# A change to a kernel

A Trainium2 kernel in Tile. Each change is traced through the code before it is run; then its result is given, and at the end why.

## The inputs

From the reference program:

~~~python
D_MODEL = 1024
BATCH = 1
SEQ = 512
DEPTH = 1
RET_HEADS = 4
RET_DK = 128
RET_DV = 256
RET_CHUNK = 128
ROPE_BASE = 10000.0
MOBA_HEADS = 8
MOBA_DH = 64
MOBA_BLOCK = 256
MOBA_TOPK = 3
MOBA_QBLOCK = 64
FFN_HIDDEN = ((8 * D_MODEL + 3 * 256 - 1) // (3 * 256)) * 256
RET_QK = RET_HEADS * RET_DK
RET_V = RET_HEADS * RET_DV
MOBA_W = MOBA_HEADS * MOBA_DH
IN_SPLITS = (RET_QK, RET_QK, RET_V, RET_V, MOBA_W, MOBA_W, MOBA_W, D_MODEL, D_MODEL)
IN_COLS = sum(IN_SPLITS)
RMS_EPS = 1e-6
GN_EPS = 1e-5
NEG = -1e30
kernel_name = "hybrid_retention_moba_block"
_drawn_inputs = setup_inputs
def setup_inputs(seed: int = 0) -> dict:
    key = jax.random.key(seed)
    ks = jax.random.split(key, 12)
    def w(k, shape, fan_in):
        return jax.random.normal(k, shape, jnp.float32) * fan_in ** -0.5
    def gain(k, shape):
        return 1.0 + 0.02 * jax.random.normal(k, shape, jnp.float32)
    return {
        "x": jax.random.normal(ks[0], (BATCH, SEQ, D_MODEL), jnp.float32),
        "norm1_w": gain(ks[1], (DEPTH, D_MODEL)),
        "w_in": w(ks[2], (DEPTH, D_MODEL, IN_COLS), D_MODEL),
        "q_norm_w": gain(ks[3], (DEPTH, MOBA_DH)),
        "k_norm_w": gain(ks[4], (DEPTH, MOBA_DH)),
        "w_ret_out": w(ks[5], (DEPTH, RET_V, D_MODEL), RET_V),
        "w_moba_out": w(ks[6], (DEPTH, MOBA_W, D_MODEL), MOBA_W),
        "w_o": w(ks[7], (DEPTH, D_MODEL, D_MODEL), D_MODEL),
        "norm2_w": gain(ks[8], (DEPTH, D_MODEL)),
        "w_ffn_gate": w(ks[9], (DEPTH, D_MODEL, FFN_HIDDEN), D_MODEL),
        "w_ffn_up": w(ks[10], (DEPTH, D_MODEL, FFN_HIDDEN), D_MODEL),
        "w_ffn_down": w(ks[11], (DEPTH, FFN_HIDDEN, D_MODEL), FFN_HIDDEN),
    }
def setup_inputs(seed=0):
    import zlib
    import numpy as np
    out = dict(_drawn_inputs(seed))
    spreads = {}
    factors = {'norm1_w': 3.57, 'q_norm_w': 8.0, 'k_norm_w': 8.0, 'norm2_w': 4.235}
    for name, (base, spread) in spreads.items():
        noise = np.random.default_rng([zlib.crc32(name.encode()), seed]).standard_normal(out[name].shape)
        drawn = base * np.exp(spread * noise) if base else spread * noise
        out[name] = __import__('jax').numpy.asarray(drawn.astype(out[name].dtype))
    for name, factor in factors.items():
        out[name] = (out[name] * factor).astype(out[name].dtype)
    return out
~~~

## The kernel

This version passes the check below.

~~~python
from contextlib import ExitStack
import numpy as np
import concourse.bass as bass
import concourse.tile as tile
from concourse import mybir
from concourse._compat import with_exitstack
F32 = mybir.dt.float32
F32R = mybir.dt.float32r
BF = mybir.dt.bfloat16
AF = mybir.ActivationFunctionType
ALU = mybir.AluOpType
AX = mybir.AxisListType
P = 128
S = 512
D = 1024
KT = D // P
NT = S // P
RH = 4
RDK = 128
RDV = 256
MH = 8
MDH = 64
FH = 2816
FT = FH // P
RMS_EPS = 1e-6
GN_EPS = 1e-5
NEG = -1e30
C_RQ, C_RK, C_RV, C_RG, C_MQ, C_MK, C_MV, C_GA, C_GB = np.cumsum(
    [0, 512, 512, 1024, 1024, 512, 512, 512, 1024]).tolist()
PAIRS = 47
SINGLES = 5
AHEAD = (3, 4)
FAHEAD = (4, 6)
STARTERS = 2
EXTRA = 0
ORDER = (("rg", 0), ("rk", 0), ("rv", 0), ("gb", 0), ("rk", 1), ("rv", 1), ("rg", 1), ("gb", 1), ("b", 0), ("b", 1), ("ga", 0), ("a", 0), ("ga", 1), ("a", 1))
WRQ = (0, 0)
RLAG = (1, 2, 3)
SLAG = (1, 1, 1)
ROT = 1
LATE = 1
RNORM = 4
QKS = 4
RGATE = (2, 0)
SUMS = 2
ATT = (3, 5)
NLAG = 1
OAHEAD = (4, 6)
SLACK = 1000
MARGIN = 0
LLAG = 1
CHUNKS = (6, 8, 8)
LEADS = {6: 4, 8: 3}
K_ID, K_ONE, K_NEG, K_TRI, K_GM, K_GN, K_COS, K_SIN = 0, 128, 256, 384, 512, 528, 544, 1056
K_ALL = 1568
V_N1, V_N2, V_Q, V_K = 0, 8, 16, 17
V_ALL = 18
def weight_plan():
    units = []
    def feat(blocks):
        assert len(blocks) % 16 == 0
        for i in range(0, len(blocks), 16):
            units.append(("F", blocks[i:i + 16]))
    def group(name, col, kts):
        return [(name, k * P, col) for k in range(kts)]
    def wino(name1, col1, name2, col2):
        quarters = ((name1, col1, 0), (name2, col2, 0), (name2, col2, 4), (name1, col1, 4))
        units.append(("W", [(n, (k0 + k) * P, c + i * P) for n, c, k0 in quarters for i in (0, 1) for k in range(4)]))
    units += [("M", (C_MQ, 0)), ("M", (C_MQ, 4)), ("M", (C_MK, 0)), ("M", (C_MK, 4)), ("X", C_MV)]
    for name, i in ORDER:
        if name == "rg":
            units.append(("X", C_RG + 512 * i))
        elif name == "rv":
            units.append(("X", C_RV + 512 * i))
        elif name == "rk" and WRQ[i]:
            wino("w_in", C_RQ + 256 * i, "w_in", C_RK + 256 * i)
        elif name == "rk":
            feat(sum([group("w_in", c + (2 * i + h) * P, KT) for h in (0, 1) for c in (C_RQ, C_RK)], []))
        elif name == "a":
            feat(sum([group("w_ret_out", (4 * i + ct) * P, KT) for ct in range(4)], []))
        elif name == "b":
            feat(sum([group("w_moba_out", (4 * i + ct) * P, 4) for ct in range(4)], []))
        else:
            c = {"ga": C_GA, "gb": C_GB}[name] + 512 * i
            wino("w_in", c + 256, "w_in", c)
    feat(sum([group("w_o", ct * P, KT) for ct in range(KT)], []))
    for c in range(len(CHUNKS)):
        for f in chunk_tiles(c)[::2]:
            wino("w_ffn_gate", f * P, "w_ffn_up", f * P)
        feat([("w_ffn_down", f * P, ct * P) for ct, f in down_order(c) if ct is not None])
    return units
def chunk_tiles(c):
    return range(sum(CHUNKS[:c]), sum(CHUNKS[:c + 1]))
def down_order(c):
    fs = list(chunk_tiles(c))
    lead = LEADS[len(fs)]
    order = [(0, f) for f in fs[:2]] + [(None, None)] + [(0, f) for f in fs[2:-2]] + [(None, None)]
    order += [(ct, f) for ct in range(1, lead) for f in fs[:-2]]
    order += [(ct, f) for ct in range(lead) for f in fs[-2:]]
    return order + [(ct, f) for ct in range(lead, KT) for f in fs]
WFIRST, WLAST = ("B11", "B21", "T1", "B22", "T2"), ("T3", "T4")
WLOAD = {"B11": 0, "B21": 3, "B22": 2}
WNEXT = {"B11": ("T1", 1), "B22": ("T3", 1), "T2": ("T4", 3), "T1": ("T2", None)}
@with_exitstack
def hybrid_block(ctx: ExitStack, tc: tile.TileContext, wall, xin, cin, out):
    nc = tc.nc
    plan = weight_plan()
    NU = len(plan)
    cp = ctx.enter_context(tc.tile_pool(name="consts", bufs=1))
    sp = ctx.enter_context(tc.tile_pool(name="acts", bufs=SINGLES))
    bp = ctx.enter_context(tc.tile_pool(name="pairs", bufs=PAIRS))
    tp = ctx.enter_context(tc.tile_pool(name="small", bufs=2))
    dp = ctx.enter_context(tc.tile_pool(name="spill", bufs=1, space=bass.MemoryType.DRAM))
    pp = ctx.enter_context(tc.tile_pool(name="psum", bufs=8, space=bass.MemoryType.PSUM))
    ctx.enter_context(tc.manual_schedule())
    def act(name, dt=F32):
        return sp.tile([P, 512], dt, name=name, tag="a")
    def big(name, dt=F32):
        return bp.tile([P, 1024], dt, name=name, tag="b")
    def halves(name, dt=F32):
        t = big(name, dt)
        return t[:, :512], t[:, 512:]
    def small(name, n, bufs=2):
        return tp.tile([P, n], F32, name=name, tag=name, bufs=bufs)
    uid = [0]
    def nm(s):
        uid[0] += 1
        return f"{s}_{uid[0]}"
    def main_ps():
        return pp.tile([P, 512], F32, name=nm("pm"), tag="bank")
    def side_ps():
        return pp.tile([P, 512], F32, name=nm("ps"), tag="bank")
    A = nc.scalar
    load = {"pe": 0.0, "dve": 0.0}
    class Paced:
        def __init__(self, engine, cost):
            self.engine, self.cost = engine, cost
        def __getattr__(self, name):
            f = getattr(self.engine, name)
            def call(out, *args, **kw):
                self.cost(max(x.free_size() for x in (out, *args) if hasattr(x, "free_size")))
                return f(out, *args, **kw)
            return call
    def dve_cost(n):
        load["dve"] += 70 + 1.08 * n
    def pe_cost(n):
        load["pe"] += max(n, 128) * 0.42
    V, T = Paced(nc.vector, dve_cost), Paced(nc.tensor, pe_cost)
    class Piece:
        def __init__(self, high, low, hlag, llag):
            self.high, self.low, self.h, self.l = high, low, None, None
            self.hlag, self.llag, self.age = hlag, hlag + llag, 0
            self.due()
        def due(self):
            if self.h is None and self.age >= self.hlag:
                self.h = self.high()
            if self.l is None and self.age >= self.llag:
                self.l = self.low(self.h)
            return self.l is not None
        def step(self):
            self.age += 1
            return self.due()
        def finish(self):
            while not self.step():
                pass
        def __getitem__(self, idx):
            self.finish()
            return self.h[idx], self.l[idx]
    later_q = []
    def later(n, f):
        later_q.append([n, f])
    def later_step():
        for e in later_q:
            e[0] -= 1
        while any(e[0] <= 0 for e in later_q):
            e = next(e for e in later_q if e[0] <= 0)
            later_q.remove(e)
            e[1]()
    raw, chunk_of = {}, {}
    pieces = {}
    porder, loads = [], []
    chunk, over = 0, []
    for u, (kind, _) in enumerate(plan):
        w = kind in "WX"
        chunk_of[u] = chunk
        loads += [(u, q, chunk + c) for q, c in (WLOAD.items() if w else ((i, i) for i in range(2)))]
        chunk += 4 if w else 2
        if w:
            mine = [(u, q) for q in WFIRST]
            porder += mine[:1] + over[:1] + mine[1:3] + (over[1:] + mine[3:] if over else mine[:2:-1])
            over = [(u, q) for q in WLAST]
        else:
            porder += over + [(u, q) for q in range(2)] * (u >= STARTERS)
            over = []
    wstate = {"next": 0, "live": 0, "cap": AHEAD, "load": 0}
    wwait = []
    def load_w(parts=1):
        if wstate["load"] >= len(loads):
            return []
        u, q, c = loads[wstate["load"]]
        wstate["load"] += 1
        t = raw[u, q] = big(f"raw{u}_{q}")
        n = 1024 // parts
        def part(i):
            s = slice(i * n, (i + 1) * n)
            nc.sync.dma_start(t[:, s], wall[c, :, s])
        return [lambda i=i: part(i) for i in range(parts)]
    def used(r):
        u, q = r
        if q == "B22" and (u, "T2") not in made:
            return
        t = raw.pop(r)
        if q not in WNEXT:
            for f in load_w():
                f()
            return
        q, c = WNEXT[q]
        if c is None:
            V.tensor_tensor(t, t, raw[u, "B22"], ALU.add)
            made.add((u, q))
            if (u, "B22") in split_w:
                used((u, "B22"))
        else:
            nc.gpsimd.dma_start(t, wall[chunk_of[u] + c], accum_op=ALU.add)
        raw[u, q] = t
    made, split_w = set(), set()
    def piece_emit():
        u, q = r = porder[wstate["next"]]
        wstate["next"] += 1
        wstate["live"] += 1
        src = raw[r]
        def high():
            h = big(f"wh{u}_{q}", F32R)
            A.copy(h, src)
            return h
        def low(h):
            l = big(f"wl{u}_{q}", F32R)
            V.tensor_tensor(l, src, h.bitcast(F32), ALU.subtract)
            split_w.add(r)
            used(r)
            return l
        p = Piece(high, low, 0, LLAG)
        pieces[u, q] = p
        wwait.append(p)
    def ready(u, q):
        return (u, q) in raw and (q != "T1" or (u, "B22") in raw)
    def advance(n):
        later_step()
        for p in list(wwait):
            if p.step():
                wwait.remove(p)
        load["dve"] = max(load["dve"], load["pe"] - SLACK)
        for _ in range(n):
            if wstate["next"] < len(porder) and ready(*porder[wstate["next"]]) and (
                    wstate["live"] < wstate["cap"][0] or (
                    wstate["live"] < wstate["cap"][1] and load["dve"] < load["pe"] - MARGIN)):
                piece_emit()
    def piece(u, q):
        while (u, q) not in pieces:
            for p in list(wwait):
                if p.step():
                    wwait.remove(p)
            if ready(*porder[wstate["next"]]):
                piece_emit()
        return pieces[u, q]
    def piece_done(u, q):
        wstate["live"] -= 1
        del pieces[u, q]
    def blk(u, i, n=1):
        q, j = divmod(i, 8)
        return piece(u, q)[:, j * P:(j + n) * P]
    def mm3(ps, st, mv, start, stop, skip=False):
        (sh, sl), (mh, ml) = st, mv
        T.matmul(ps, lhsT=sh, rhs=mh, start=start, stop=False, skip_group_check=skip)
        T.matmul(ps, lhsT=sh, rhs=ml, start=False, stop=False, skip_group_check=skip)
        T.matmul(ps, lhsT=sl, rhs=mh, start=False, stop=stop, skip_group_check=skip)
    waiting = []
    def settle():
        for p in list(waiting):
            if p.step():
                waiting.remove(p)
    def split(name, src, scale=None, lag=0):
        lows = []
        def high():
            h, l = halves(name, F32R)
            lows.append(l)
            if scale is None:
                A.copy(h, src)
            else:
                A.activation(h, src, AF.Copy, scale=scale)
            return h
        def low(h):
            l = lows[0]
            if scale is None:
                V.tensor_tensor(l, src, h.bitcast(F32), ALU.subtract)
            else:
                V.scalar_tensor_tensor(l, src, scale, h.bitcast(F32), ALU.mult, ALU.subtract)
            return l
        p = Piece(high, low, lag, SLAG[2])
        waiting.append(p)
        return p
    def rsqrt(name, v, n, bufs=2):
        s = small(name + "_s", n)
        y = small(name + "_y", n, bufs)
        t = small(name + "_t", n)
        A.activation(s, v, AF.Sqrt)
        V.reciprocal(y, s)
        V.tensor_tensor(t, y, y, ALU.mult)
        V.tensor_tensor(t, t, v, ALU.mult)
        V.tensor_scalar(t, t, -0.5, 1.5, ALU.mult, ALU.add)
        V.tensor_tensor(y, y, t, ALU.mult)
        return y
    warm = cp.tile([P, 1], F32, name="warm")
    V.memset(warm, 1.0)
    A.activation(warm, warm, AF.Sqrt)
    vec = cp.tile([P, V_ALL], F32, name="vec")
    cst = cp.tile([P, K_COS], F32, name="cst")
    xv, xt, first = big("xv"), {}, []
    xt[0] = xv[:, V_ALL:V_ALL + S]
    for k in range(0, KT, 2):
        xt[k + 1], xt[k + 2] = halves(f"x{k}")
        first += load_w(2)
    nc.sync.dma_start(xv[:, :V_ALL + S], xin[:, :V_ALL + S])
    first[0]()
    for k in range(1, KT):
        nc.sync.dma_start(xt[k], xin[:, V_ALL + k * S:V_ALL + (k + 1) * S])
        first[k]()
    nc.sync.dma_start(cst[:, :K_TRI], cin[:, :K_TRI])
    nc.sync.dma_start(cst[:, K_TRI:], cin[:, K_TRI:K_COS])
    cs = big("cs")
    nc.sync.dma_start(cs, cin[:, K_COS:K_ALL])
    cosT, sinT = cs[:, :512], cs[:, 512:]
    ident = cst[:, K_ID:K_ID + P]
    tri = cst[:, K_TRI:K_TRI + P]
    ones = cst[:, K_ONE:K_ONE + P]
    def two(x):
        return x.rearrange("p (u c) -> p u c", u=2)
    class Wino:
        def __init__(self, name):
            self.name, self.m, self.src = name, {}, {}
        def put(self, m, k, src, scale=None):
            if k % 2 == 0:
                self.m[m, k // 2] = halves(f"{self.name}{m}{k}", F32R)
            h, l = (x[:, (k % 2) * 256:(k % 2) * 256 + 256] for x in self.m[m, k // 2])
            if scale is None:
                A.copy(h, src)
            else:
                src, x = src
                A.activation(h, x, AF.Copy, scale=scale)
            return lambda: V.tensor_tensor(l, src, h.bitcast(F32), ALU.subtract)
        def add(self, k, f):
            lo, hi = slice(0, 256), slice(256, 512)
            if k < 4:
                self.src[k] = f
                s = act(nm("ws"))
                V.tensor_tensor(s[:, lo], f[:, lo], f[:, hi], ALU.subtract)
                a = self.put("S3", k, s[:, lo])
                b = self.put("A11", k, f[:, lo])
                a()
                b()
            else:
                k -= 4
                g = self.src.pop(k)
                s, s4 = act(nm("ws")), act(nm("ws"))
                V.tensor_tensor(s[:, lo], f[:, hi], g[:, hi], ALU.subtract)
                a = self.put("S1", k, s[:, lo])
                V.scalar_tensor_tensor(s[:, hi], s[:, lo], -1.0, g[:, lo], ALU.mult, ALU.subtract)
                b = self.put("S2", k, s[:, hi])
                a()
                V.scalar_tensor_tensor(s4[:, lo], s[:, hi], -1.0, f[:, lo], ALU.mult, ALU.subtract)
                a = self.put("A12", k, f[:, lo])
                b()
                b = self.put("S4", k, s4[:, lo])
                a()
                a = self.put("A22", k, f[:, hi])
                b()
                a()
        def sums(self, f):
            lo, hi = ([x[:, :, c:c + 256] for x in f] for c in (0, 256))
            s = {}
            def step(m, j, a, b):
                def go():
                    t = s[m, j] = act(nm("ws"))
                    if isinstance(a, str):
                        V.scalar_tensor_tensor(two(t), two(s[a, j]), -1.0, b, ALU.mult, ALU.subtract)
                    else:
                        V.tensor_tensor(two(t), a, b, ALU.subtract)
                    h, l = self.m[m, j] = halves(f"{self.name}{m}{j}", F32R)
                    A.copy(h, t)
                    return lambda: V.tensor_tensor(l, t, h.bitcast(F32), ALU.subtract)
                return go
            todo = [step("S1", j, hi[j + 2], hi[j]) for j in (0, 1)]
            todo += [step("S2", j, "S1", lo[j]) for j in (0, 1)]
            todo += [step("S4", j, "S2", lo[j + 2]) for j in (0, 1)]
            todo += [step("S3", j, lo[j], hi[j]) for j in (0, 1)]
            return todo
        def __call__(self, m, k):
            c = slice((k % 2) * 256, (k % 2) * 256 + 256)
            return tuple(x[:, c] for x in self.m[m, k // 2])
    hW, mw, hf = Wino("h"), {}, {}
    acc1 = act("acc1")
    for k in range(KT):
        if k % 2 == 0:
            hf[k // 2] = big(f"hf{k}")
        f = two(hf[k // 2])[:, k % 2]
        n1 = xv[:, V_N1 + k:V_N1 + k + 1]
        V.tensor_scalar(f, xt[k], n1, None, ALU.mult)
        c = slice(k % 2 * 512, k % 2 * 512 + 512)
        if k % 2 == 0:
            wh, wl = big(f"mh{k}", F32R), big(f"ml{k}", F32R)
        w = raw[k // 4, k // 2 % 2][:, c]
        m = ("A11", "A21") if k < 4 else ("A12", "A22")
        lows = [hW.put(m[0], k % 4, (f[:, :256], xt[k][:, :256]), n1)]
        A.copy(wh[:, c], w)
        lows.append(hW.put(m[1], k % 4, (f[:, 256:], xt[k][:, 256:]), n1))
        lows[0]()
        V.tensor_tensor(wl[:, c], w, wh[:, c].bitcast(F32), ALU.subtract)
        lows[1]()
        mw[k] = (wh[:, c], wl[:, c])
        if k % 2 == 1:
            used((k // 4, k // 2 % 2))
        if k == 0:
            A.activation(acc1, xt[k], AF.Square)
        else:
            sq = act(nm("sq"))
            A.activation(sq, xt[k], AF.Square)
            V.tensor_tensor(acc1, acc1, sq, ALU.add)
    V.tensor_copy(vec, xv[:, :V_ALL])
    sums = hW.sums([two(hf[j]) for j in range(4)])
    identb = cp.tile([P, P], BF, name="identb")
    negb = cp.tile([P, P], BF, name="negb")
    def row_factor(name, accs):
        ps = side_ps()
        for t in range(NT):
            for i, a in enumerate(accs):
                T.matmul(ps[:, 2 * t:2 * t + 2], lhsT=a[:, t * P:(t + 1) * P], rhs=ones[:, 0:2],
                         start=i == 0, stop=i == len(accs) - 1)
        v = small(name + "_v", NT)
        V.tensor_scalar(v, ps[:, 0:2 * NT].rearrange("p (t c) -> p t c", c=2)[:, :, 0], 1.0 / D, RMS_EPS,
                        ALU.mult, ALU.add)
        return rsqrt(name, v, NT, 1)
    def row_bcast(name, r, then=None):
        dg = []
        def diag():
            for t in range(NT):
                d = tp.tile([P, P], F32, name=nm("dg"), tag="dg", bufs=4)
                V.tensor_scalar(d, ident, st[r][:, t:t + 1], None, ALU.mult)
                dg.append(d)
        def spread():
            ps = side_ps()
            for t in range(NT):
                T.matmul(ps[:, t * P:(t + 1) * P], lhsT=ones, rhs=dg[t], start=True, stop=True)
            st[name] = act(name)
            A.copy(st[name], ps)
            if then:
                then()
        return [diag, None, spread]
    st = {}
    bg = []
    def run_bg(n):
        for _ in range(n):
            if bg:
                f = bg.pop(0)
                if f:
                    f()
            settle()
    cur = [0]
    def tok_double(mov, evac):
        pss = [main_ps() for _ in range(NT)]
        lows = []
        for k in range(KT):
            for t in range(NT):
                m = ("A11", "A21", "A12", "A22")[k // 4 * 2 + t // 2]
                mm3(pss[t], tuple(x[:, t % 2 * P:t % 2 * P + P] for x in hW(m, k % 4)), mov(k), k == 0, k == KT - 1)
            advance(1)
            for l in lows:
                l()
            lows = [sums.pop(0)() for _ in range(SUMS) if sums and k < KT - 1 and cur[0]]
            run_bg(1)
        for t in range(NT):
            evac(t, pss[t])
        cur[0] += 2
    wpend = []
    def feat_blocks(blocks, nbg=1):
        pos = 0
        banks = {}
        for b in blocks:
            if callable(b):
                b()
                continue
            g, moving, first, last, evac = b
            if first:
                banks[g] = main_ps()
            u = cur[0] + pos // 16
            mv = moving()
            if isinstance(mv, list):
                for i, m in enumerate(mv):
                    mm3(banks[g][:, i * 256:(i + 1) * 256], blk(u, pos % 16), m, first and i == 0, last, True)
            else:
                mm3(banks[g], blk(u, pos % 16), mv, first, last)
            pos += 1
            if pos % 4 == 0:
                if pos % 8 == 0:
                    piece_done(u, (pos - 1) % 16 // 8)
                advance(1)
            elif pos % 2 == 0:
                later_step()
            if last:
                evac(banks.pop(g))
            if pos % 4 == 0:
                run_bg(nbg)
        assert pos % 16 == 0
        cur[0] += pos // 16
    def feat_section(groups, nbg=1):
        feat_blocks([(i, lambda k=k, m=m: m(k), k == 0, k == n - 1, e)
                     for i, (n, m, e) in enumerate(groups) for k in range(n)], nbg)
    wpend = []
    def wino_finish():
        if wpend:
            wpend.pop(0)()
    def wino_prod(w, u, bank, m, q, start, stop, out):
        pc = piece(u, q)
        tok = plan[u][0] == "X"
        for i in (0, 1):
            for k in range(4):
                if tok:
                    st, mv = tuple(x[:, i * P:(i + 1) * P] for x in w(m, k)), pc[:, k * 256:(k + 1) * 256]
                else:
                    st, mv = pc[:, (4 * i + k) * P:(4 * i + k + 1) * P], w(m, k)
                mm3(bank[:, i * 256:(i + 1) * 256], st, mv, start and i == k == 0, stop and k == 3, True)
            if i == 1:
                piece_done(u, q)
            advance(1)
            if i == 1:
                later(1, lambda: out(bank))
            run_bg(1)
    def wino_unit(w, ev):
        u = cur[0]
        cur[0] += 1
        X = main_ps()
        wino_prod(w, u, X, "A11", "B11", True, False, ev.p1)
        wino_finish()
        Z = main_ps()
        wino_prod(w, u, Z, "A12", "B21", True, True, ev.c11)
        Y = main_ps()
        wino_prod(w, u, Y, "S1", "T1", True, False, ev.p5)
        def second():
            wino_prod(w, u, Y, "S4", "B22", False, True, ev.c12 if alone else lambda y: None)
        def both(x):
            ev.u2(x)
            if not alone:
                later(1, lambda: ev.c12(Y))
        alone = not wpend
        wino_finish()
        if not alone:
            second()
        wino_prod(w, u, X, "S2", "T2", False, False, both)
        if alone:
            second()
        assert not wpend
        wpend.append(lambda: wino_prod(w, u, X, "S3", "T3", False, False, ev.c22))
        wpend.append(lambda: wino_prod(w, u, X, "A22", "T4", False, True, ev.c21))
    class Quarters:
        def __init__(self, out):
            self.out, self.a, self.b = out, big(nm("qa")), big(nm("qb"))
        def p1(self, x):
            A.copy(self.a[:, :512], x)
        def p5(self, y):
            A.activation(self.a[:, 512:], y, AF.Copy, scale=-1.0)
        def u2(self, x):
            A.activation(self.b[:, :512], x, AF.Copy, scale=-1.0)
        def c11(self, z):
            a = self.a[:, :512]
            V.tensor_tensor(a, z, a, ALU.add)
            later(1, lambda: self.out(0, 0, a))
        def c12(self, y):
            b = self.b[:, :512]
            V.tensor_tensor(b, b, y, ALU.subtract)
            later(1, lambda: self.out(0, 1, b))
        def c22(self, x):
            self.free, b = self.a[:, 512:], self.b[:, 512:]
            V.tensor_tensor(b, self.free, x, ALU.subtract)
            later(1, lambda: self.out(1, 1, b))
        def c21(self, x):
            self.out(1, 0, x)
    mqT, mkT = {}, {}
    r1 = {}
    ss = cp.tile([P, 2, NT, MH], F32, name="ss")
    qraw, kraw = {}, {}
    def qk_evac(i, tiles):
        def f(t, ps):
            if t % 2 == 0:
                tiles[t], tiles[t + 1] = halves(nm("qk"))
            sq = act(nm("sqh"))
            A.copy(tiles[t], ps)
            A.activation(sq, ps, AF.Square)
            V.tensor_reduce(ss[:, i, t, :], sq.rearrange("p (h d) -> p h d", d=MDH), AX.X, ALU.add)
        return f
    def qk_scales():
        n = 2 * NT * MH
        v = small("ssv", n, 1)
        v4 = v.rearrange("p (a t h) -> p a t h", a=2, t=NT)
        V.tensor_tensor(v4, ss, st["r1sq"].unsqueeze(1).unsqueeze(3).to_broadcast([P, 2, NT, MH]), ALU.mult)
        V.tensor_scalar(v, v, 1.0 / MDH, RMS_EPS, ALU.mult, ALU.add)
        y = rsqrt("ssr", v, n, 1)
        y4 = y.rearrange("p (a t h) -> p a t h", a=2, t=NT)
        V.tensor_tensor(y4, y4, st["r1"].unsqueeze(1).unsqueeze(3).to_broadcast([P, 2, NT, MH]), ALU.mult)
        V.tensor_scalar(st["qs"], y[:, :NT * MH], MDH ** -0.5, None, ALU.mult)
        st["ks"] = y4[:, 1]
    def k_norm(t):
        rw = kraw[t].rearrange("p (h d) -> p h d", d=MDH)
        V.tensor_tensor(rw, rw, st["ks"][:, t, :].unsqueeze(2).to_broadcast([P, MH, MDH]), ALU.mult)
    def q_transpose(g):
        ps = side_ps()
        for t in range(NT):
            T.transpose(ps[:, t * P:(t + 1) * P], qraw[t][:, g * P:(g + 1) * P], ident)
        mqT[g] = split(f"mq{g}", ps, None, SLAG[0])
    def split_heads(name, src, scale, lag):
        H, L = big(name + "h", F32R), big(name + "l", F32R)
        own = [(slice(r * MDH, (r + 1) * MDH), slice(r * 512, (r + 1) * 512)) for r in (0, 1)]
        for x in (H, L):
            for p, c in own:
                nc.gpsimd.memset(x[p, 512 - c.start:1024 - c.start].bitcast(F32), 0.0)
        def high():
            for p, c in own:
                A.activation(H[p, c], src[p], AF.Copy, scale=scale[p])
            return H
        def low(h):
            for p, c in own:
                V.scalar_tensor_tensor(L[p, c], src[p], scale[p], H[p, c].bitcast(F32), ALU.mult, ALU.subtract)
            return L
        p = Piece(high, low, lag, SLAG[2])
        waiting.append(p)
        return p
    def k_transpose(g):
        ps = side_ps()
        for t in range(NT):
            T.transpose(ps[:, t * P:(t + 1) * P], kraw[t][:, g * P:(g + 1) * P], ident)
        mkT[g] = split_heads(f"mk{g}", ps, st["wqk"], SLAG[0])
    st["qs"] = cp.tile([P, NT * MH], F32, name="qs")
    def norm1_rows():
        V.tensor_copy(identb, ident)
        V.tensor_copy(negb, cst[:, K_NEG:K_NEG + P])
        st["r1"] = row_factor("r1", [acc1])
        st["r1sq"] = small("r1sq", NT, 1)
        V.tensor_tensor(st["r1sq"], st["r1"], st["r1"], ALU.mult)
        st["wqk"] = small("wqk", 1, 1)
        V.tensor_tensor(st["wqk"], vec[:, V_Q:V_Q + 1], vec[:, V_K:V_K + 1], ALU.mult)
    tok_double(lambda k: mw[k], qk_evac(0, qraw))
    bg.append(norm1_rows)
    for g in range(4):
        bg.append(lambda g=g: q_transpose(g))
    bg += row_bcast("r1b", "r1")
    def k_pieces(k):
        u, q = cur[0] + k // 4, k % 4 // 2
        x = piece(u, q)[:, k % 2 * 512:k % 2 * 512 + 512]
        if k % 2 == 1:
            piece_done(u, q)
        return x
    held = {}
    def k_mov(k):
        if k not in held:
            held[k] = k_pieces(k)
        return held[k]
    tok_double(k_mov, qk_evac(1, kraw))
    bg += [None] * QKS + [qk_scales]
    for t in range(NT):
        bg.append(lambda t=t: k_norm(t))
    for g in range(4):
        bg.append(lambda g=g: k_transpose(g))
    mv = {}
    def mv_out(pair, u, x):
        for i in (0, 1):
            t = 2 * pair + i
            if i == 0 and t not in mv:
                mv[t], mv[t + 1] = halves(f"mv{t}")
            A.activation(mv[t][:, u * 256:(u + 1) * 256], x[:, i * 256:(i + 1) * 256], AF.Copy,
                         scale=st["r1"][:, t:t + 1])
        if (pair, u) == (1, 0):
            for n in range(len(items) + ATT[1]):
                bg.append(lambda n=n: att_step(n))
    for _ in range(EXTRA):
        for f in load_w():
            f()
    wino_unit(hW, Quarters(mv_out))
    srg_ev = {}
    items = []
    for g in range(MH // 2):
        items += [(g, (0, 1), 0), None, (g, (0, 1), 1), None] + [(g, (r,), i) for i in (2, 3) for r in (0, 1)]
    att = {}
    def att_scores(g, heads, i):
        W, d, n = (i + 1) * P, slice(i * P, (i + 1) * P), len(heads)
        h = g * 2 + heads[0]
        kh, kl = (two(x)[:, heads[0]:heads[0] + n, :W] for x in mkT[g][:, :])
        ps = side_ps()[:, :n * W].rearrange("p (u c) -> p u c", u=n)
        mm3(ps, mqT[g][:, d], (kh, kl), True, False)
        T.matmul(ps[:, :, d], lhsT=identb, rhs=negb.unsqueeze(1).to_broadcast([P, n, P]), start=False, stop=True)
        mx, nb, l, rl = (small(x, 2, 6) for x in ("mx", "nb", "l", "rl"))
        V.tensor_reduce(mx[:, :n], ps, AX.X, ALU.max)
        q = st["qs"][:, i * MH + h:i * MH + h + n]
        V.scalar_tensor_tensor(nb[:, :n], mx[:, :n], -1.0, q, ALU.mult, ALU.mult)
        p = act(nm("p"))
        for x in range(n):
            A.activation(p[:, x * W:(x + 1) * W], ps[:, x], AF.Exp, bias=nb[:, x:x + 1], scale=q[:, x:x + 1],
                         accum_out=l[:, x:x + 1])
        def norm():
            V.reciprocal(rl[:, :n], l[:, :n])
            for x in range(n):
                o = p[:, x * W:(x + 1) * W]
                V.tensor_scalar(o, o, rl[:, x:x + 1], None, ALU.mult)
        later(NLAG, norm)
        att[g, heads, i] = p
    pT, PT = {}, (0, 512, 0, 256)
    def pt_tile(g, r, j):
        x = pT[g][r if j < 2 else 2]
        return x, PT[j] + (384 * r if j >= 2 else 0)
    def att_transpose(g, heads, i):
        p = att.pop((g, heads, i))
        W = (i + 1) * P
        ps = side_ps()
        for j in range(len(heads) * (i + 1)):
            T.transpose(ps[:, j * P:(j + 1) * P], p[:, j * P:(j + 1) * P], ident)
        if i == 0:
            pT[g] = [big(nm("pt")) for _ in range(3)]
        for x, r in enumerate(heads):
            y, a = ps[:, x * W:(x + 1) * W], pT[g][r]
            if i == 0:
                A.copy(a[:, :P], y)
                continue
            A.copy(a[:, i * P:i * P + 4 * P].rearrange("p (u c) -> p u c", c=P)[:, 0:4:3, :],
                   y[:, :2 * P].rearrange("p (u c) -> p u c", u=2))
            if i >= 2:
                b, o = pt_tile(g, r, 2)
                o += (i - 2) * P
                A.copy(b[:, o:o + W - 2 * P], y[:, 2 * P:])
    def att_values(g):
        ps = side_ps()
        for j in range(NT):
            for r in (0, 1):
                x, o = pt_tile(g, r, j)
                h = 2 * g + r
                T.matmul(ps[r * MDH:(r + 1) * MDH, j * P:], lhsT=mv[j][:, h * MDH:(h + 1) * MDH],
                         rhs=x[:, o:o + S - j * P], start=j == 0, stop=j == NT - 1, skip_group_check=True)
        del pT[g]
        moT[g] = split(f"moT{g}", ps, None, SLAG[0])
    def att_step(n):
        for f, lag in ((att_transpose, ATT[0]), (att_scores, 0)):
            if 0 <= n - lag < len(items) and items[n - lag]:
                f(*items[n - lag])
        m = n - ATT[1]
        if 0 <= m < len(items) and items[m] and items[m][1:] == ((1,), NT - 1):
            att_values(items[m][0])
    moT = {}
    srg = {}
    def rg_unit(n):
        def out(pair, i, x):
            if (pair, i) == (1, 0):
                A.copy(ev.free, x)
                x = ev.free
            srg[2 * n + i, pair] = x
            if (pair, i) == (1, 0):
                gates(n)
                ret_done("rg")
        ev = Quarters(out)
        wino_unit(hW, ev)
    ready_gates = []
    def gates(n):
        ready_gates.append(n)
        for m in (0, 1):
            if ready_gates.count(m) == 2:
                ready_gates[:] = [x for x in ready_gates if x != m]
                bg.extend([None] * RGATE[m] + [lambda h=2 * m + i, p=p: ret_gate(h, p) for i in (0, 1) for p in (0, 1)])
    due = ["rg", "rg", "rv", "rv"]
    def ret_done(name):
        due.remove(name)
        if not due:
            later(1, ret_finish)
    rT = {}
    class Two:
        def __init__(self, h, l):
            self.h, self.l = h, l
        def __getitem__(self, idx):
            return self.h[idx], self.l[idx]
    def rot_out(h0):
        def f(r, c, x):
            a, b = halves(nm("rot"))
            hf = RDK // 2
            if h0 is None:
                c, h = c
                V.tensor_tensor(a, x, cosT, ALU.mult)
                V.tensor_tensor(b[:hf], x[hf:], sinT[hf:], ALU.mult)
                V.tensor_tensor(b[hf:], x[:hf], sinT[:hf], ALU.mult)
                V.tensor_tensor(a, a, b, ALU.add)
                (rqT, rkT)[c][h] = split(f"r{c}_{h}", a, None, SLAG[1])
                return
            cos, sin = (y[:, r * 256:(r + 1) * 256].unsqueeze(1).to_broadcast([P, 2, 256]) for y in (cosT, sinT))
            V.tensor_tensor(two(a), two(x), cos, ALU.mult)
            V.tensor_tensor(two(b)[:hf], two(x)[hf:], sin[hf:], ALU.mult)
            V.tensor_tensor(two(b)[hf:], two(x)[:hf], sin[:hf], ALU.mult)
            V.tensor_tensor(a, a, b, ALU.add)
            if (c, h0) not in rT:
                H, L = big(f"rH{c}_{h0}", F32R), big(f"rL{c}_{h0}", F32R)
                rT[c, h0] = H, L
                for i in (0, 1):
                    s = slice(i * 512, (i + 1) * 512)
                    (rqT, rkT)[c][h0 + i] = Two(H[:, s], L[:, s])
            H, L = (two(y)[:, :, r * 256:(r + 1) * 256] for y in rT[c, h0])
            later(ROT, lambda: A.copy(H, two(a)))
            later(ROT + 1, lambda: V.tensor_tensor(L, two(a), H.bitcast(F32), ALU.subtract))
        return f
    rqT, rkT = {}, {}
    rv = {}
    def rv_out(h0):
        def f(pair, i, x):
            rv[h0 + i, pair] = split(f"rv{h0 + i}_{pair}", x, None, 0 if (pair, i) == (1, 0) else SLAG[1])
            if (pair, i) == (1, 0):
                a, b = ([lambda h=h, j=j: ret_scores(h, j) for j in range(NT)] for h in (h0, h0 + 1))
                v, w = ([lambda h=h, p=p: ret_values(h, p) for p in range(2)] for h in (h0, h0 + 1))
                bg.extend(a + b[:2] + [None, None] + v + b[2:] + [None] * 4 + w + [None])
                gates(h0 // 2)
                ret_done("rv")
        return f
    sk = small("sk", RH * NT, 1)
    V.tensor_tensor(sk.rearrange("p (h t) -> p h t", t=NT),
                    cst[:, K_GM:K_GM + 16].rearrange("p (h t) -> p h t", t=NT),
                    st["r1sq"].unsqueeze(1).to_broadcast([P, RH, NT]), ALU.mult)
    gq = small("gq", RH * NT, 1)
    V.tensor_tensor(gq.rearrange("p (h t) -> p h t", t=NT),
                    cst[:, K_GN:K_GN + 16].rearrange("p (h t) -> p h t", t=NT),
                    st["r1"].unsqueeze(1).to_broadcast([P, RH, NT]), ALU.mult)
    gq2 = small("gq2", RH * NT, 1)
    V.tensor_tensor(gq2, gq, gq, ALU.mult)
    sc, ro = {}, {}
    mvs = cp.tile([P, RH * NT, 2], F32, name="mvs")
    sc_off = {0: ("a", 0), 1: ("b", 0), 2: ("c", 0), 3: ("b", 384)}
    def ret_scores(h, j):
        n0 = min(j * P, 256)
        w = S - n0
        ps = side_ps()
        mm3(ps[:, :w], rkT[h][:, j * P:(j + 1) * P], rqT[h][:, n0:], True, True)
        key, off = sc_off[j]
        if off == 0:
            sc[h, key] = halves(nm("sc"), F32R)
        H, L = sc[h, key]
        d0 = j * P - n0
        s = sk[:, h * NT + j:h * NT + j + 1]
        tmp = tp.tile([P, P], F32, name=nm("dia"), tag="dg", bufs=4)
        rest = S - (j + 1) * P
        o, d = slice(off + P, off + P + rest), slice(off, off + P)
        def first():
            V.scalar_tensor_tensor(tmp, ps[:, d0:d0 + P], s, tri, ALU.mult, ALU.mult)
            if rest:
                A.activation(H[:, o], ps[:, d0 + P:w], AF.Copy, scale=s)
        def second():
            A.copy(H[:, d], tmp)
            if rest:
                V.scalar_tensor_tensor(L[:, o], ps[:, d0 + P:w], s, H[:, o].bitcast(F32), ALU.mult, ALU.subtract)
        later(RLAG[0], first)
        later(RLAG[1], second)
        later(RLAG[2], lambda: V.tensor_tensor(L[:, d], tmp, H[:, d].bitcast(F32), ALU.subtract))
    def ret_values(h, pair):
        ps = side_ps()
        for i in (2 * pair, 2 * pair + 1):
            c = (i % 2) * 256
            for j in range(i + 1):
                key, off = sc_off[j]
                o = off + (i - j) * P
                mm3(ps[:, c:c + 256], tuple(x[:, o:o + P] for x in sc[h, key]),
                    rv[h, j // 2][:, (j % 2) * 256:(j % 2) * 256 + 256], j == 0, j == i)
        def stats():
            for i in (0, 1):
                bs = tp.tile([P, 6], F32, name=nm("bs"), tag="bs", bufs=4)
                V.bn_stats(bs, ps[:, i * 256:(i + 1) * 256])
                V.bn_aggr(mvs[:, h * NT + 2 * pair + i, :], bs)
            if pair == 0:
                ro[h, 0], ro[h, 1] = halves(f"ro{h}")
            A.copy(ro[h, pair], ps)
        later(1, stats)
    def ret_stats():
        v = small("gnv", RH * NT, 1)
        V.tensor_tensor(v, mvs[:, :, 1], gq2, ALU.mult)
        V.tensor_scalar(v, v, GN_EPS, None, ALU.add)
        y = rsqrt("gn", v, RH * NT, 1)
        V.tensor_tensor(y, y, gq, ALU.mult)
        st["gn"] = y
        st["gb"] = b = small("gb", RH * NT, 1)
        V.scalar_tensor_tensor(b, mvs[:, :, 0], -1.0, y, ALU.mult, ALU.mult)
    def ret_gate(h, pair):
        x = srg[h, pair]
        sg = act(nm("sg"))
        for i in (0, 1):
            t = 2 * pair + i
            c = slice(i * 256, (i + 1) * 256)
            A.activation(sg[:, c], x[:, c], AF.Sigmoid, scale=st["r1"][:, t:t + 1])
        def gate():
            for i in (0, 1):
                t = 2 * pair + i
                c = slice(i * 256, (i + 1) * 256)
                V.scalar_tensor_tensor(x[:, c], x[:, c], st["r1"][:, t:t + 1], sg[:, c], ALU.mult, ALU.mult)
        later(1, gate)
    def ret_norm(h, pair):
        o = ro[h, pair]
        for i in (0, 1):
            c = slice(i * 256, (i + 1) * 256)
            x = h * NT + 2 * pair + i
            A.activation(o[:, c], o[:, c], AF.Identity, scale=st["gn"][:, x:x + 1], bias=st["gb"][:, x:x + 1])
        later(1, lambda: V.tensor_tensor(o, o, srg[h, pair], ALU.mult))
    retT = {}
    def ret_transpose(f):
        h, half = divmod(f, 2)
        ps = side_ps()
        for t in range(NT):
            c = (t % 2) * 256 + half * P
            T.transpose(ps[:, t * P:(t + 1) * P], ro[h, t // 2][:, c:c + P], ident)
        retT[f] = split(f"ret{f}", ps, None, SLAG[0])
    def ret_finish():
        bg.append(ret_stats)
        bg.append(None)
        order = [(h, x) for h in range(RH) for x in range(2)]
        for n in range(len(order) + RNORM):
            if n < len(order):
                bg.append(lambda n=n: ret_norm(*order[n]))
            if n >= RNORM:
                bg.append(lambda f=n - RNORM: ret_transpose(f))
    def hmov(k):
        m = ("A11", "A21") if k < 4 else ("A12", "A22")
        return [hW(x, k % 4) for x in m]
    def rk_unit(n):
        h = 2 * n
        if WRQ[n]:
            wino_unit(hW, Quarters(rot_out(h)))
        else:
            blocks = [((c, x), lambda k=k: hmov(k), k == 0, k == KT - 1,
                       lambda ps, c=c, x=x: later(1, lambda: rot_out(None)(0, (c, x), ps)))
                      for x in (h, h + 1) for c in (0, 1) for k in range(KT)]
            feat_blocks(blocks[:2] + [wino_finish] + blocks[2:8] + [wino_finish] + blocks[8:])
    def rv_unit(n):
        wino_unit(hW, Quarters(rv_out(2 * n)))
    sga, sgb, mixT = {}, {}, {}
    def tokens(row, i):
        return row[:, i * 256:(i + 1) * 256].unsqueeze(1).to_broadcast([P, 2, 256])
    def gate_out(dst, ct0):
        tiles = {}
        def f(r, c, x):
            if c not in tiles:
                tiles[c] = big(nm("g"))
                ct = ct0 + 2 * (1 - c)
                for i in (0, 1):
                    dst[ct + i] = tiles[c][:, i * 512:(i + 1) * 512]
            g = two(tiles[c])[:, :, r * 256:(r + 1) * 256]
            V.tensor_tensor(g, two(x), tokens(st["r1b"], r), ALU.mult)
            later(1, lambda: A.activation(g, g, AF.Sigmoid))
        return f
    def b_evac(ct):
        def f(ps):
            V.tensor_tensor(sgb[ct], ps, sgb[ct], ALU.mult)
        return f
    def a_evac(ct):
        def f(ps):
            m = sga.pop(ct)
            V.tensor_tensor(m, ps, m, ALU.mult)
            V.tensor_tensor(m, m, sgb.pop(ct), ALU.add)
            mixT[ct] = split(f"mix{ct}", m, None, SLAG[1])
        return f
    def branch(cts, n, mov, evac):
        blocks = [(ct, lambda k=k: mov[k][:, :], k == 0, k == n - 1, evac(ct)) for ct in cts for k in range(n)]
        feat_blocks(blocks[:2] + [wino_finish] + blocks[2:8] + [wino_finish] + blocks[8:])
    make = {
        "rg": rg_unit, "rk": rk_unit, "rv": rv_unit,
        "ga": lambda n: wino_unit(hW, Quarters(gate_out(sga, 4 * n))),
        "gb": lambda n: wino_unit(hW, Quarters(gate_out(sgb, 4 * n))),
        "a": lambda n: branch(range(4 * n, 4 * n + 4), KT, retT, a_evac),
        "b": lambda n: branch(range(4 * n, 4 * n + 4), 4, moT, b_evac),
    }
    for name, n in ORDER:
        make[name](n)
    assert not bg
    x2 = {}
    x2d = dp.tile([P, KT, S], F32, name="x2d")
    acc2, hfs = [], {}
    h2 = Wino("h2")
    for k in range(KT):
        if k % 2 == 0:
            x2[k], x2[k + 1] = halves(f"xr{k}")
        nc.gpsimd.dma_start(x2[k], xin[:, V_ALL + k * S:V_ALL + (k + 1) * S])
    def o_evac(ct):
        def f(ps):
            V.tensor_tensor(x2[ct], ps, x2[ct], ALU.add)
            if ct % 2 == 0:
                hfs[ct], hfs[ct + 1] = halves(f"h2f{ct}")
            hf = hfs.pop(ct)
            V.tensor_scalar(hf, x2[ct], vec[:, V_N2 + ct:V_N2 + ct + 1], None, ALU.mult)
            h2.add(ct, hf)
            sq = act(nm("sq"))
            A.activation(sq, x2[ct], AF.Square)
            if 0 < ct < KT - LATE:
                nc.gpsimd.dma_start(acc2[0], sq, accum_op=ALU.add)
            else:
                acc2.append(sq)
            nc.sync.dma_start(x2d[:, ct, :], x2.pop(ct))
        return f
    wstate["cap"] = OAHEAD
    feat_section([(KT, lambda k: mixT[k][:, :], o_evac(ct)) for ct in range(KT)])
    gT = {}
    def norm2_a():
        st["r2"] = row_factor("r2", acc2)
    unscaled = []
    def scaled(f):
        if "r2b" in st:
            f()
        else:
            unscaled.append(f)
    def scale_now():
        for f in unscaled:
            f()
    class Hidden:
        def __init__(self, f):
            self.f = f
            self.a, self.b = big(nm("fa")), big(nm("fb"))
        def p1(self, x):
            A.copy(self.a[:, :512], x)
        def p5(self, y):
            A.activation(self.a[:, 512:], y, AF.Copy, scale=-1.0)
        def u2(self, x):
            A.activation(self.b[:, :512], x, AF.Copy, scale=-1.0)
        def c11(self, z):
            a = self.a[:, :512]
            V.tensor_tensor(a, z, a, ALU.add)
            scaled(self.gate)
        def gate(self):
            a = self.a[:, :512]
            V.tensor_tensor(two(a), two(a), tokens(st["r2b"], 0), ALU.mult)
            later(1, lambda: A.activation(a, a, AF.Silu))
        def c12(self, y):
            b = self.b[:, :512]
            V.tensor_tensor(b, b, y, ALU.subtract)
        def c22(self, x):
            V.tensor_tensor(self.b[:, 512:], self.a[:, 512:], x, ALU.subtract)
        def c21(self, x):
            scaled(lambda: self.gate2(x))
        def gate2(self, x):
            a = self.a[:, 512:]
            V.tensor_tensor(two(a), two(x), tokens(st["r2b"], 1), ALU.mult)
            later(1, lambda: A.activation(a, a, AF.Silu))
            if self.f in chunk_tiles(len(CHUNKS) - 1):
                b = self.b.rearrange("p (h u c) -> p h u c", h=2, u=2)
                V.tensor_tensor(b, b, two(st["r2b"]).unsqueeze(2).to_broadcast([P, 2, 2, 256]), ALU.mult)
            later(2, lambda: V.tensor_tensor(self.b, self.b, self.a, ALU.mult))
            later(3, self.done)
        def done(self):
            h, l = big(f"gh{self.f}", F32R), big(f"gl{self.f}", F32R)
            src = self.b.rearrange("p (h u c) -> p u h c", h=2, u=2)
            hv, lv = (x.rearrange("p (u h c) -> p u h c", h=2, u=2) for x in (h, l))
            A.copy(hv, src)
            for i in (0, 1):
                gT[self.f + i] = tuple(x[:, i * 512:(i + 1) * 512] for x in (h, l))
            later(1, lambda: V.tensor_tensor(lv, src, hv.bitcast(F32), ALU.subtract))
    def hidden(f):
        while f not in gT:
            later_step()
        return gT[f]
    acc = {}
    def down(c, ct):
        def e(ps):
            if c == 0:
                if ct % 2 == 0:
                    acc[ct], acc[ct + 1] = halves(f"acc{ct}")
                A.copy(acc[ct], ps)
                return
            a = acc[ct]
            if c < len(CHUNKS) - 1:
                V.tensor_tensor(a, ps, a, ALU.add)
            if c == len(CHUNKS) - 2:
                V.tensor_tensor(a, a, st["r2b"], ALU.mult)
                nc.gpsimd.dma_start(a, x2d[:, ct, :], accum_op=ALU.add)
            if c == len(CHUNKS) - 1:
                o = act(nm("o"))
                n = 1 if ct < KT - 1 else 2
                for t in (slice(i * S // n, (i + 1) * S // n) for i in range(n)):
                    V.tensor_tensor(o[:, t], ps[:, t], a[:, t], ALU.add)
                    nc.sync.dma_start(out[:, ct, t], o[:, t])
        return e
    wstate["cap"] = FAHEAD
    bg += [None] * 4 + [norm2_a, None, None] + row_bcast("r2b", "r2", scale_now)
    for c in range(len(CHUNKS)):
        for f in chunk_tiles(c)[::2]:
            wino_unit(h2, Hidden(f))
        fs = list(chunk_tiles(c))
        feat_blocks([wino_finish if ct is None else
                     (ct, lambda f=f: hidden(f), f == fs[0], f == fs[-1], down(c, ct))
                     for ct, f in down_order(c)])
    assert cur[0] == NU
def _consts():
    c = np.zeros((P, K_ALL), np.float32)
    p = np.arange(P)
    c[:, K_ID:K_ID + P] = np.eye(P)
    half = RDK // 2
    inv = (10000.0 ** (-np.arange(half) / half)).astype(np.float32)
    ang = (np.arange(S, dtype=np.float32)[None, :] * inv[:, None]).astype(np.float64)
    c[:half, K_COS:K_COS + S] = c[half:, K_COS:K_COS + S] = np.cos(ang)
    c[:half, K_SIN:K_SIN + S] = np.sin(ang)
    c[half:, K_SIN:K_SIN + S] = -np.sin(ang)
    c[:, K_TRI:K_TRI + P] = p[None, :] >= p[:, None]
    c[:, K_NEG:K_NEG + P] = np.where(p[None, :] > p[:, None], NEG, 0.0)
    c[:, K_ONE:K_ONE + P] = 1.0
    for h in range(RH):
        lg = np.log1p(-2.0 ** (-5.0 - h))
        for t in range(NT):
            c[:, K_GM + h * NT + t] = np.exp(-(t * P + p) * lg) * RDK ** -0.5
            c[:, K_GN + h * NT + t] = np.exp((t * P + p) * lg)
    return c
def kernel(**inputs):
    import concourse.bacc as bacc
    from concourse.bass_utils import run_bass_kernel_spmd
    w = {n: np.asarray(inputs[n])[0] for n in
         ("w_in", "w_ret_out", "w_moba_out", "w_o", "w_ffn_gate", "w_ffn_up", "w_ffn_down")}
    plan = weight_plan()
    rows = []
    for kind, what in plan:
        if kind == "M":
            c, k = what
            rows += [w["w_in"][r * P:(r + 2) * P, c:c + 512].reshape(2, P, 512).transpose(1, 0, 2)
                     for r in (k, k + 2)]
        elif kind == "X":
            rows += [w["w_in"][r * P:(r + 4) * P, c:c + 256].reshape(4, P, 256).transpose(1, 0, 2)
                     for r, c in ((0, what), (0, what + 256), (4, what + 256), (4, what))]
        else:
            rows += [np.concatenate([w[name][r:r + P, c:c + P] for name, r, c in what[i:i + 8]], axis=1)
                     for i in range(0, len(what), 8)]
    wall = np.stack([r.reshape(P, 1024) for r in rows])
    x = np.asarray(inputs["x"])[0]
    xin = np.empty((P, V_ALL + KT * S), np.float32)
    xin[:, V_ALL:] = x.T.reshape(KT, P, S).transpose(1, 0, 2).reshape(P, KT * S)
    xin[:, V_N1:V_N1 + 8] = np.asarray(inputs["norm1_w"])[0].reshape(KT, P).T
    xin[:, V_N2:V_N2 + 8] = np.asarray(inputs["norm2_w"])[0].reshape(KT, P).T
    xin[:, V_Q] = np.tile(np.asarray(inputs["q_norm_w"])[0], 2)
    xin[:, V_K] = np.tile(np.asarray(inputs["k_norm_w"])[0], 2)
    arrays = {"wall": wall, "xin": xin, "cin": _consts()}
    nc = bacc.Bacc("TRN2", target_bir_lowering=False, num_devices=1)
    args = [nc.dram_tensor(n, a.shape, F32, kind="ExternalInput").ap() for n, a in arrays.items()]
    args.append(nc.dram_tensor("out", (P, KT, S), F32, kind="ExternalOutput").ap())
    with tile.TileContext(nc) as tc:
        hybrid_block(tc, *args)
    r = run_bass_kernel_spmd(nc, [arrays], core_ids=[0])
    o = np.asarray(r.results[0]["out"]).reshape(P, KT, S)
    return np.ascontiguousarray(o.transpose(2, 1, 0).reshape(1, S, D))
~~~

## The check

Each version is built for the chip and then run in the instruction-level simulator with its race detector on. The run must end, and the outputs must be finite and agree with the reference within bounds. A version can fail by a data race, a semaphore race, a deadlock, NaN or inf, wrong values, a read of memory that it has not written, or a refusal by the build. The simulator fills memory that was never written with NaN and refuses most reads of bytes that still belong to an earlier tile. Tile gives a tile its slot at its first write; tiles of one tag take their slots in the order in which the code first writes them, while other ready work may be reordered; a deadlock over slots is found when the kernel is built. The race detector takes semaphore waits and drains, with what follows from them, as order. Queue order serves between TensorE's matmuls and transposes, except in the row-tile case below; on another engine it does not order a compute instruction's write after an earlier compute instruction's read, whatever the distance. It also counts as data races, when nothing orders them, two engines on one PSUM bank and 32-partition quadrant, reads included; two matmuls from different row tiles of one tiling mode into one bank and quadrant; and two Pool instructions in which different Q7 cores both read or both write the same 16 partitions, the cores being counted from each operand's start partition. A wait on an engine's compute instruction covers its earlier compute instructions. Most reads of SBUF or PSUM bytes last written under another tensor's name are refused, padding included.

## Change 1, to the kernel above

~~~diff
--- before.py
+++ after.py
@@ -32,7 +32,7 @@
 AHEAD = (3, 4)
 FAHEAD = (4, 6)
 STARTERS = 2
-EXTRA = 0
+EXTRA = 1
 ORDER = (("rg", 0), ("rk", 0), ("rv", 0), ("gb", 0), ("rk", 1), ("rv", 1), ("rg", 1), ("gb", 1), ("b", 0), ("b", 1), ("ga", 0), ("a", 0), ("ga", 1), ("a", 1))
 WRQ = (0, 0)
 RLAG = (1, 2, 3)
~~~

### Trace

1. The single hunk sets `EXTRA = 0` to `EXTRA = 1`. This makes `for _ in range(EXTRA): for f in load_w(): f()` run once before the mv `wino_unit`. It touches one `raw` tile of tag "b" (47 slots of 4 KiB), one sync-queue DMA and `wstate["load"]`. No shape, PSUM bank or pool size changes.

2. Is the added DMA legal and correctly addressed? `load_w` takes the next `(u, q, c)` from `loads` and writes all of `t` from `wall[c, :, s]`. Its name is keyed by `(u, q)`, and `raw[u, q]` is written before `piece_emit` reads it. At the tail, `if wstate["load"] >= len(loads): return []` stops the run one load earlier. The data and indices close.

3. Does the extra tile stay an extra? The start makes four loads (k = 0, 2, 4, 6), and each tile finished in the first loop calls `load_w` again, so four raws stay live. In an X unit, B21, T3 and T4 have no entry in `WNEXT` and each brings one load. B11, T1, T2 and T4 share a tile in place, and so do B22 and T3. That is three loads against three releases, so four raws stay four. One extra makes it five until `loads` runs out.

4. Could the new DMA race with a slot's old user? A slot is taken only after its former tile is released, and Tile orders that. The question becomes one of room: first writes follow the code's order, so a tile that needs a 48th slot waits on a release that lies later in the code.

5. Where is "b" fullest? The background queue must be timed. After the second `tok_double` it holds 13 entries, and the mv unit runs 10. In rg0, A11 and T3 take the rest, then A12, S1 and T4 follow. `mv_out(1, 0, …)` then queues the attention steps. S4 and T2 run steps 0 to 3. In rk0 the pending T3 takes 4 and 5, positions 4 and 8 take 6 and 7, T4 takes 8 and 9, and positions 12 to 32 take 10 to 15. rv0 has nothing pending, so its A11 product runs 16 and 17 and its A12 product 18 and 19.

6. Step 7, an early point: hW 16, cs 1, raw 4, mq 4, mk 8, mv 2, rg0's quarters 2 and pT[0] 3 make 40, plus pieces. With pieces at 5 to 7 slots this fits the old version; the new one has one less to spare.

7. Step 19, the sharp point. `att_transpose` for item 16 (g = 2, i = 0) writes two tiles of `pT[2]`, while `pT[1]` still has three, since `att_values(1)` comes at step 15 + 5 = 20. Counting: hW 16, cs 1, raw 4, mq and mk of g = 2 and 3 are 2 + 4 = 6, mv 2, srg of rg0 2 (both quarter tiles are kept), pT 3 + 2 = 5, moT[0] 1, rq and rk of heads 0 and 1 4, and rv0's `qa` 1 (written by `p1` after A11). That is 42.

8. Pieces at step 19: the second half of A12 has just called `piece_done` and then `advance(1)`, and `run_bg` follows. For rv0 `porder` is B11, B21, T1, T2, B22. The cap `wstate["live"] < 3` always admits a third when ready, so T1 has high and low, T2 has both, and B22 has its high, its low being one step behind. That is 5 slots.

9. The old total is therefore 42 + 5 = 47, exactly `PAIRS`. A fourth piece is conditional on `load["dve"]`; the old version passes, so it cannot have pushed past 47 there.

10. With the fifth raw the total is 48. The second `pT[2]` tile then has no slot. Releases of `pT[1]` (step 20), hW, mq, mk, rq, srg and the raws all depend on instructions written after it. The scalar engine stands at that copy in its in-order stream, and TensorE's A12-and-later products need highs made by the same engine.

11. Other dense places, such as the FFN chunks with a cap of 6 pieces, lose a slot likewise, but step 19 comes first.

12. Forecast: nothing reads unwritten bytes, and the arithmetic is untouched; the fault is one slot too many, which the build should find as a cycle. The remaining doubt is the hand count of pieces, where one fewer live tile would leave room.

Verdict before the run: it deadlocks (chance of passing: 17 in 100).

### Result

The version deadlocked.

~~~text
DeadlockException: Deadlock detected!
Tile qb_140_1984 (needed by I-2407, InstActivation from kernel.py::571) is waiting for a slot of tag 'b' of pool 'pairs' (bufs=47); all of that tag's slots are held by cs_106, g_163_2237, hA110_113, hA112_138, hA120_165, hA122_192, hA210_116, hA212_141, hA220_168, hA222_195, hS10_374, hS11_378, hS20_420, hS21_424, hS30_485, hS31_489, hS40_453, hS41_457, moT0_1493, moT1_1812, moT2_2090, moT3_2316, qa_139_1983, qa_52_800, qb_53_801, r0_0_1315, r0_1_1593, r1_0_1491, r1_1_1683, raw10_1_2001, raw11_0_2147, raw11_1_2302, raw12_B11_2332, raw12_B21_2359, rv0_0_1851, rv0_1_2298, rv1_0_2049, rv1_1_2197, [cut]
If the tiles on a line above must be live at the same time, raise bufs= for their tag or give some of them another tag.
  line 1142, in kernel: with tile.TileContext(nc) as tc:
~~~

## Why change 1 failed

Another version passed the same check. Against the failing version:

~~~diff
--- before.py
+++ after.py
@@ -32,7 +32,8 @@
 AHEAD = (3, 4)
 FAHEAD = (4, 6)
 STARTERS = 2
-EXTRA = 1
+EXTRA = 0
+FEXTRA = 2
 ORDER = (("rg", 0), ("rk", 0), ("rv", 0), ("gb", 0), ("rk", 1), ("rv", 1), ("rg", 1), ("gb", 1), ("b", 0), ("b", 1), ("ga", 0), ("a", 0), ("ga", 1), ("a", 1))
 WRQ = (0, 0)
 RLAG = (1, 2, 3)
@@ -1081,6 +1082,9 @@
                     nc.sync.dma_start(out[:, ct, t], o[:, t])
         return e
     wstate["cap"] = FAHEAD
+    for _ in range(FEXTRA):
+        for f in load_w():
+            f()
     bg += [None] * 4 + [norm2_a, None, None] + row_bcast("r2b", "r2", scale_now)
     for c in range(len(CHUNKS)):
         for f in chunk_tiles(c)[::2]:
~~~

`EXTRA = 1` issues one more `load_w` before the mv unit. Each later load replaces a finished raw, so five raw tiles stay live instead of four; the message lists five (raw10_1, raw11_0, raw11_1, raw12_B11, raw12_B21).

The tile refused is qb_140, of the gb0 unit. Its first write is `u2`, the activation into `self.b[:, :512]` after the S2 product. Thirty-eight holders are printed and nine of the 47 are cut. The printed ones include hW's 16 tiles, cs, four moT, four r, four rv, rg0's two quarters, gb0's qa and g, and the five raws.

A raw comes free only after its piece's low, which goes into another "b" tile first written after qb. The r and rv tiles come free only after later `ret_scores` and `ret_values` matmuls, and TensorE must first run the S3 product, which accumulates into the bank X that `u2` has yet to read. hW must serve the remaining units, and moT needs later weight pieces. So qb waits for slots whose release waits behind it. With four raws there is likely exactly one slot for qb.

The deciding rule is Tile's, at the build: a tag's tiles take slots in order of first write, and under `manual_schedule` each engine keeps the written order, so work behind a write that finds no slot cannot free one. The message shows qb_140 refused with all 47 slots held. `EXTRA = 0` cures the fault by removing the fifth raw there. The extra loads move to `FEXTRA`, past the retention and attention phase.

On a chip. The build stops while the instructions are being ordered, so no program exists and nothing reaches a chip.

The trace in hindsight. The forecast was right, and step 3 (four raws become five) decided it; but the place, steps 7 to 10, was wrong. The message names gb0's qb_140, with moT0 to moT3 already made, so the build got past step 19.

Step 10 is false: "all depend on instructions written after it" does not close a cycle. `pT[1]` is released by `att_values(1)`, TensorE work whose operands exist by then, so TensorE could likely go on past the waiting copy and free three slots.

Step 11 is false in "step 19 comes first": the build got past step 19 and stopped in gb0, a dense place that the trace does not count. The FFN chunks do lose a slot, but the passing version holds two extra raws there and builds.

Step 9 is unsound in "the old version passes, so it cannot have pushed past 47 there": as with step 10, a tile that waits for a slot is no deadlock if another engine can free one.

The sum 42 + 5 = 47 recounts correctly, but no run shows it.

To carry over. When a prefetch adds one tile that stays live in a full shared tag, count the holders at each dense first write, and call it a deadlock only if every release there needs work stuck behind that write; work on another engine may free a slot first.
